# A change to a kernel

A Trainium2 kernel in Tile. Each change is traced through the code before it is run; then its result is given, and at the end why.

## The inputs

From the reference program:

~~~python
D_MODEL = 1024
BATCH = 1
SEQ = 1024
DEPTH = 1
POOL_WIDTH = D_MODEL // 2
POOL_GROUPS = 4
POOL_GROUP_DIM = POOL_WIDTH // POOL_GROUPS
POOL_WINDOWS = (2, 4, 8, 16)
ATTN_WIDTH = D_MODEL - POOL_WIDTH
N_DIFF_HEADS = 4
DIFF_HEAD_DIM = ATTN_WIDTH // (2 * N_DIFF_HEADS)
DIFF_V_DIM = 2 * DIFF_HEAD_DIM
IN_PROJ_WIDTH = POOL_WIDTH + 3 * ATTN_WIDTH
Q_BLOCK = 128
NUM_BUCKETS = 32
MAX_DISTANCE = 128
D_FF = 2816
CONV_WIDTH = 3
NORM_EPS = 1e-6
SUBLN_EPS = 1e-5
NEG_INF = -1e30
kernel_name = "hybrid_pool_diffattn_convffn"
_drawn_inputs = setup_inputs
def setup_inputs(seed: int = 0) -> dict:
    key = jax.random.key(seed)
    ks = jax.random.split(key, 20)
    f32 = jnp.float32
    nrm = lambda k, shape, s: jax.random.normal(k, shape, f32) * s
    return {
        "x": jax.random.normal(ks[0], (BATCH, SEQ, D_MODEL), f32),
        "norm_mix_g": 1.0 + nrm(ks[1], (DEPTH, D_MODEL), 0.02),
        "w_in": nrm(ks[2], (DEPTH, D_MODEL, IN_PROJ_WIDTH), D_MODEL ** -0.5),
        "pool_w": nrm(ks[3], (DEPTH, POOL_GROUPS, POOL_GROUP_DIM, POOL_GROUP_DIM), POOL_GROUP_DIM ** -0.5),
        "pool_scale": 1.0 + nrm(ks[4], (DEPTH, POOL_WIDTH), 0.1),
        "lambda_q1": nrm(ks[5], (DEPTH, DIFF_HEAD_DIM), 0.1),
        "lambda_k1": nrm(ks[6], (DEPTH, DIFF_HEAD_DIM), 0.1),
        "lambda_q2": nrm(ks[7], (DEPTH, DIFF_HEAD_DIM), 0.1),
        "lambda_k2": nrm(ks[8], (DEPTH, DIFF_HEAD_DIM), 0.1),
        "subln_g": 1.0 + nrm(ks[9], (DEPTH, DIFF_V_DIM), 0.02),
        "rel_bias": nrm(ks[10], (NUM_BUCKETS, N_DIFF_HEADS), 0.5),
        "w_out": nrm(ks[11], (DEPTH, D_MODEL, D_MODEL), D_MODEL ** -0.5),
        "norm_ffn_g": 1.0 + nrm(ks[12], (DEPTH, D_MODEL), 0.02),
        "ffn_w_in": nrm(ks[13], (DEPTH, D_MODEL, 2 * D_FF), D_MODEL ** -0.5),
        "ffn_conv_w": nrm(ks[14], (DEPTH, CONV_WIDTH, D_FF), CONV_WIDTH ** -0.5),
        "ffn_conv_b": nrm(ks[15], (DEPTH, D_FF), 0.01),
        "ffn_w_out": nrm(ks[16], (DEPTH, D_FF, D_MODEL), D_FF ** -0.5),
        "norm_final_g": 1.0 + nrm(ks[17], (D_MODEL,), 0.02),
    }
def setup_inputs(seed=0):
    import zlib
    import numpy as np
    out = dict(_drawn_inputs(seed))
    spreads = {}
    factors = {'lambda_q1': 60.075,
     'lambda_k2': 3.1,
     'subln_g': 5.376,
     'norm_ffn_g': 4.739,
     'ffn_conv_b': 26.335,
     'norm_final_g': 8.257}
    for name, (base, spread) in spreads.items():
        noise = np.random.default_rng([zlib.crc32(name.encode()), seed]).standard_normal(out[name].shape)
        drawn = base * np.exp(spread * noise) if base else spread * noise
        out[name] = __import__('jax').numpy.asarray(drawn.astype(out[name].dtype))
    for name, factor in factors.items():
        out[name] = (out[name] * factor).astype(out[name].dtype)
    return out
~~~

## The kernel

This version passes the check below.

~~~python
import math
from contextlib import ExitStack
import concourse.bass as bass
import concourse.tile as tile
from concourse import mybir
from concourse.masks import make_identity
from concourse._compat import with_exitstack
F32 = mybir.dt.float32
F32R = mybir.dt.float32r
AF = mybir.ActivationFunctionType
ALU = mybir.AluOpType
PSUM = bass.MemoryType.PSUM
P = 128
S = 1024
D = 1024
KC = D // P
NT = S // P
NH = 4
FF = 2816
NCT = FF // P
POOL_W = (2, 4, 8, 16)
EPS = 1e-6
SUB_EPS = 1e-5
LAM_INIT = 0.8 - 0.6 * math.exp(-0.3 * 0)
NEG = -1e30
TW = 384
DOWN = [3] * 6 + [4]
PRODUCTS = "1675243"
QK = 10
OUT_GROUPS = ((3, 2), (1, 0, 4), (5, 6, 7))
FIRST = ("q0", "k0", "v0")
LOADS = "x0 g x1 x2 q0 k0 s x3 v0"
SHARE = (5, 7)
PLAN = ("b0 a00 a01 q1 a02 k1 v1 a03 b1 p3 a10 q2 a11 a12 v2 a13 k2 p2 b2 a20 a21 q3 p0 a22 p1 a23 v3 k3 "
        "b3 a30 a31 a32 a33")
OUT_PLAN = "w0 x r00 r01 r02 r03 r04 r05 r06 r07 w1 r10 r11 r12 r13 r14 r15 r16 r17"
@with_exitstack
def trunk_kernel(ctx, tc, x, norm_mix_g, w_in, pool_w, rows, line, rel_bias, w_out, norm_ffn_g,
                 ffn_w_in, ffn_w_out, norm_final_g, onehot, out):
    nc = tc.nc
    x, out, w_in, w_out = x[0], out[0], w_in[0], w_out[0]
    ffn_w_in, ffn_w_out = ffn_w_in[0], ffn_w_out[0]
    scratch = nc.dram_tensor("bias_row", (NH, 512), F32).ap()
    act_d = nc.dram_tensor("act_rows", (FF, S), F32).ap()
    x1_d = nc.dram_tensor("x1_rows", (S, D), F32).ap()
    const = ctx.enter_context(tc.tile_pool(name="const", bufs=1))
    small = ctx.enter_context(tc.tile_pool(name="small", bufs=4))
    st_ws, st_slots, st_big, st_att = ExitStack(), ExitStack(), ExitStack(), ExitStack()
    slots = st_slots.enter_context(tc.tile_pool(name="slots", bufs=8))
    ws = st_ws.enter_context(tc.tile_pool(name="ws", bufs=2))
    big = st_big.enter_context(tc.tile_pool(name="big", bufs=4, side="right"))
    att = st_att.enter_context(tc.tile_pool(name="att", bufs=1))
    ps_a = ctx.enter_context(tc.tile_pool(name="ps_a", bufs=1, space=PSUM))
    def slot(dt, name):
        return slots.tile([P, S], dt, tag="y", name=name)
    def sc_ps(name):
        return ps_a.tile([P, 512], F32, tag="sc", bufs=3, name=name)
    def pv_ps(name):
        return ps_a.tile([P, 512], F32, tag="pv", bufs=1, name=name)
    def tp_ps(name):
        return ps_a.tile([P, 4, P], F32, tag="tp", bufs=2, name=name)
    def mm_ps(name):
        return ps_a.tile([P, 512], F32, tag="mm", bufs=2, name=name)
    def split(hi, lo, src, lo_eng=None):
        nc.scalar.copy(hi, src)
        (lo_eng or nc.gpsimd).tensor_tensor(lo, src, hi.bitcast(F32), op=ALU.subtract)
    def psplit(hi, lo, src):
        nc.scalar.copy(hi, src)
        nc.vector.tensor_tensor(lo, src, hi.bitcast(F32), op=ALU.subtract)
    def load_raw(src, name):
        if name in ("k0", "v0"):
            raw = slot(F32, f"raw_{name}").rearrange("p (k c) -> p k c", c=P)
        else:
            raw = ws.tile([P, KC, P], F32, tag="raw", bufs=1, name=f"raw_{name}")
        nc.sync.dma_start(raw, src)
        return raw
    def split_w(raw, name):
        if name == "v0":
            hi, lo = [slot(F32R, f"{n}_{name}").rearrange("p (k c) -> p k c", c=P) for n in ("whi", "wlo")]
        else:
            hi = ws.tile([P, KC, P], F32R, tag="whi", name=f"whi_{name}")
            lo = ws.tile([P, KC, P], F32R, tag="wlo", name=f"wlo_{name}")
        split(hi, lo, raw)
        return hi, lo
    def load_w(src, name):
        return split_w(load_raw(src, name), name)
    def newton(r, var, name):
        t = small.tile([P, 1], F32, tag="rt", name=f"rt_{name}")
        nc.vector.scalar_tensor_tensor(t, var, r, r, op0=ALU.mult, op1=ALU.mult)
        nc.vector.tensor_scalar(t, t, -0.5, 1.5, op0=ALU.mult, op1=ALU.add)
        r2 = small.tile([P, 1], F32, tag="rr", name=f"rr_{name}")
        nc.vector.tensor_tensor(r2, r, t, op=ALU.mult)
        return r2
    def row_rstd(src, sq, name):
        ss = small.tile([P, 1], F32, tag="ss", name=f"ss_{name}")
        nc.scalar.activation(sq, src, AF.Square, accum_out=ss)
        var = small.tile([P, 1], F32, tag="var", name=f"var_{name}")
        nc.vector.tensor_scalar(var, ss, 1.0 / D, EPS, op0=ALU.mult, op1=ALU.add)
        r = small.tile([P, 1], F32, tag="rs", name=f"rs_{name}")
        lg = small.tile([P, 1], F32, tag="lg", name=f"lg_{name}")
        nc.scalar.activation(lg, var, AF.Ln)
        nc.scalar.activation(r, lg, AF.Exp, scale=-0.5)
        return newton(r, var, name)
    def scale_rows(dst, src, r, g, share):
        if share:
            nc.vector.tensor_scalar(dst, src, r, None, op0=ALU.mult)
            nc.gpsimd.tensor_tensor(dst, dst, g, op=ALU.mult)
        else:
            nc.vector.scalar_tensor_tensor(dst, src, r, g, op0=ALU.mult, op1=ALU.mult)
    def to_channels(xn, hi, lo, t, name):
        for q in range(2):
            if name == "f" and q:
                tp = sc_ps(f"tp_{name}_{t}_{q}").rearrange("p (k c) -> p k c", c=P)
            else:
                tp = tp_ps(f"tp_{name}_{t}_{q}")
            for k in range(4):
                nc.tensor.transpose(tp[:, k, :], xn[:, (4 * q + k) * P:(4 * q + k + 1) * P], ident)
            psplit(hi[q][:, :, t * P:(t + 1) * P], lo[q][:, :, t * P:(t + 1) * P], tp)
    def mm3(ps, wh, wl, hh, hl, first, last):
        nc.tensor.matmul(ps, wh, hh, start=first, stop=False)
        nc.tensor.matmul(ps, wh, hl, start=False, stop=False)
        nc.tensor.matmul(ps, wl, hh, start=False, stop=last)
    nc.scalar.preload_act_table_set("natural_log_exp_and_others")
    ident = const.tile([P, P], F32, name="ident")
    make_identity(nc, ident)
    flip = const.tile([P, P], F32, name="flip")
    nc.gpsimd.memset(flip, 0.0)
    nc.gpsimd.affine_select(out=flip, in_=flip, compare_op=ALU.not_equal, fill=1.0, base=1 - P,
                            pattern=[[1, P]], channel_multiplier=1)
    ones = const.tile([P, P], F32R, name="ones")
    one_f = att.tile([P, P], F32, tag="vt", bufs=1, name="one_f")
    nc.vector.memset(one_f, 1.0)
    nc.vector.tensor_copy(ones, one_f)
    def w_in_src(c):
        return w_in[:, c * P:(c + 1) * P].rearrange("(k p) c -> p k c", p=P)
    def load_x(t):
        xt = att.tile([P, D], F32, tag="p", bufs=4, name=f"x_{t}")
        nc.sync.dma_start(xt, x[t * P:(t + 1) * P, :])
        return xt
    prow = att.tile([96, P], F32, tag="ln", bufs=3, name="prow")
    flat = att.tile([P, 276], F32, tag="ln", bufs=3, name="flat")
    lam_in = flat[:, 0:256].rearrange("p (j c) -> p j c", c=64)
    recfar = const.tile([P, 20], F32, name="recfar")
    rec_sb, far = recfar[:, 0:16], recfar[:, 16:20]
    rb = const.tile([33, NH], F32, name="rb")
    oh = att.tile([33, 512], F32, tag="ln", bufs=3, name="oh")
    def load_params():
        nc.vector.memset(rb[32:33, :], NEG)
        nc.sync.dma_start(rb[0:32, :], rel_bias)
        nc.sync.dma_start(oh, onehot)
        nc.sync.dma_start(flat, line.to_broadcast((P, 276)))
        nc.sync.dma_start(prow[0:93, :], rows)
    prm = const.tile([P, 96], F32, name="prm")
    gsub = const.tile([P, 1], F32, name="gsub")
    nlam = const.tile([P, 1], F32, name="nlam")
    def small_params():
        r_ps = sc_ps("r_ps")
        nc.tensor.matmul(r_ps[0:NH, :], rb, oh, start=True, stop=True)
        r_sb = att.tile([NH, 512], F32, tag="vt", bufs=1, name="r_sb")
        nc.vector.tensor_copy(r_sb, r_ps[0:NH, :])
        nc.sync.dma_start(scratch, r_sb)
        prm_ps = sc_ps("prm_ps")
        nc.tensor.transpose(prm_ps[:, 0:93], prow[0:93, :], ident[0:93, 0:93])
        nc.vector.tensor_copy(prm[:, 0:93], prm_ps[:, 0:93])
        nc.vector.tensor_scalar(gsub, prm[:, 92:93], 1.0 - LAM_INIT, None, op0=ALU.mult)
        nc.vector.tensor_copy(recfar, flat[:, 256:276])
        lam_s = const.tile([P, 2], F32, name="lam_s")
        lam_p = att.tile([P, 64], F32, tag="hank", bufs=1, name="lam_p")
        for j in range(2):
            nc.vector.tensor_tensor_reduce(lam_p, lam_in[:, 2 * j, :], lam_in[:, 2 * j + 1, :], 1.0, 0.0,
                                           ALU.mult, ALU.add, lam_s[:, j:j + 1])
        lam_e = const.tile([P, 2], F32, name="lam_e")
        nc.scalar.activation(lam_e, lam_s, AF.Exp)
        nc.vector.tensor_tensor(nlam, lam_e[:, 1:2], lam_e[:, 0:1], op=ALU.subtract)
        nc.vector.tensor_scalar(nlam, nlam, -LAM_INIT, None, op0=ALU.add)
    g_bc = att.tile([P, D], F32, tag="qk", bufs=QK, name="g_mix")
    hTh = [big.tile([P, 4, S], F32R, tag="h", name=f"hTh{q}") for q in range(2)]
    hTl = [big.tile([P, 4, S], F32R, tag="h", name=f"hTl{q}") for q in range(2)]
    def load_step(s):
        if s[0] == "x":
            xs[int(s[1])] = load_x(int(s[1]))
        elif s == "g":
            nc.sync.dma_start(g_bc, norm_mix_g.to_broadcast((P, D)))
        elif s == "s":
            load_params()
        else:
            first_raw[s] = load_raw(w_in_src(dict(q0=4, k0=8, v0=12)[s]), s)
    xs, first_raw, first_w, first_evac, first_ps = {}, {}, {}, {}, {}
    for s in LOADS.split():
        load_step(s)
    def first_bank(n, half):
        ps = (sc_ps if n == "v0" else mm_ps)(f"z_{n}_{half}")
        first_ps[n, half] = ps
        return ps
    def first_units(qt):
        half = qt // 2
        if half:
            if qt == 3:
                for n in FIRST:
                    proj_half(first_bank(n, 1), *first_w[n], 1)
                    with tc.high_priority():
                        first_evac[n](1, first_ps[n, 1])
            return
        for n in FIRST:
            if qt % 2 == 0:
                first_bank(n, half)
            ps = first_ps[n, half][:, (qt % 2) * 256:(qt % 2) * 256 + 256]
            wh, wl = first_w[n]
            cs = slice(qt * 256, qt * 256 + 256)
            for k in range(KC):
                mm3(ps, wh[:, k, :], wl[:, k, :], hTh[k // 4][:, k % 4, cs], hTl[k // 4][:, k % 4, cs],
                    k == 0, k == KC - 1)
            if qt % 2:
                with tc.high_priority():
                    first_evac[n](half, first_ps[n, half])
    SC = 64 ** -0.5
    def proj_half(ps, wh, wl, half):
        cs = slice(half * 512, half * 512 + 512)
        for k in range(KC):
            mm3(ps, wh[:, k, :], wl[:, k, :], hTh[k // 4][:, k % 4, cs], hTl[k // 4][:, k % 4, cs],
                k == 0, k == KC - 1)
    def inproj(c, name, evac):
        wh, wl = load_w(w_in_src(c), name)
        for half in range(2):
            ps = mm_ps(f"z_{name}_{half}")
            proj_half(ps, wh, wl, half)
            with tc.high_priority():
                evac(half, ps)
    def q_sink(h):
        q = [att.tile([P, S], F32R, tag="qk", bufs=QK, name=f"q{h}_{c}") for c in range(2)]
        def evac(half, ps):
            cs = slice(half * 512, half * 512 + 512)
            for c in range(2):
                hi = q[c][64 * c:64 * c + 64, cs]
                lo = q[c][64 - 64 * c:128 - 64 * c, cs]
                src = ps[64 * c:64 * c + 64, :]
                nc.scalar.mul(hi, src, SC)
                nc.vector.scalar_tensor_tensor(lo, src, SC, hi.bitcast(F32), op0=ALU.mult, op1=ALU.subtract)
        return q, evac
    def k_sink(h):
        kh = [(slot(F32R, f"kh{h}_{c}") if h == 1 else
               att.tile([P, S], F32R, tag="qk", bufs=QK, name=f"kh{h}_{c}")) for c in range(2)]
        kl = slot(F32R, f"kl{h}") if h == 1 else att.tile([P, S], F32R, tag="qk", bufs=QK, name=f"kl{h}")
        def evac(half, ps):
            cs = slice(half * 512, half * 512 + 512)
            for c in range(2):
                src = ps[64 * c:64 * c + 64, :]
                own = kh[c][64 * c:64 * c + 64, cs]
                nc.scalar.copy(own, src)
                nc.scalar.copy(kh[c][64 - 64 * c:128 - 64 * c, cs], src)
                nc.vector.tensor_tensor(kl[64 * c:64 * c + 64, cs], src, own.bitcast(F32), op=ALU.subtract)
        return (kh, kl), evac
    def v_sink(h):
        vh = att.tile([P, S], F32R, tag="qk", bufs=QK, name=f"vh{h}")
        if h == 1:
            vl = slot(F32R, f"vl{h}")
        else:
            vl = att.tile([P, S], F32R, tag="pl" if h == 3 else "qk", bufs=3 if h == 3 else QK, name=f"vl{h}")
        vh, vl = [a.rearrange("p (t e) -> p t e", e=P) for a in (vh, vl)]
        def evac(half, ps):
            vt = att.tile([P, 512], F32, tag="vt", bufs=1, name=f"vt{h}_{half}")
            nc.scalar.copy(vt, ps)
            tp = mm_ps(f"tpv{h}_{half}").rearrange("p (t e) -> p t e", e=P)
            for j in range(4):
                nc.tensor.transpose(tp[:, j, :], vt[:, j * P:(j + 1) * P], ident)
            psplit(vh[:, 4 * half:4 * half + 4, :], vl[:, 4 * half:4 * half + 4, :], tp)
        return (vh, vl), evac
    for t in range(NT):
        if t == 1:
            first_w.update({n: split_w(first_raw[n], n) for n in FIRST})
            q0, first_evac["q0"] = q_sink(0)
            k0, first_evac["k0"] = k_sink(0)
            v0, first_evac["v0"] = v_sink(0)
            small_params()
        if t not in xs:
            xs[t] = load_x(t)
        xt = xs[t]
        sq = att.tile([P, S], F32, tag="pl", bufs=3, name=f"sq_{t}")
        r = row_rstd(xt, sq, f"m{t}")
        scale_rows(xt, xt, r, g_bc, t in SHARE)
        with tc.high_priority():
            to_channels(xt, hTh, hTl, t, "m")
        if t % 2 == 1:
            first_units(t // 2)
    yT = [None] * 8
    def softmax_map(h, tb, i, c, q, kh, kl, s, negm, sums):
        w = (i + 1) * P
        near = P if i == 0 else (2 * P if i % 2 else 3 * P)
        ns = w - near
        chunks = [(ns, w)] + [(a, min(a + 512, ns)) for a in range(0, ns, 512)]
        mx = small.tile([P, 4], F32, tag="mx", bufs=6, name=f"mx{h}_{i}_{c}")
        for n, (a, b) in enumerate(chunks):
            o = sc_ps(f"s{h}_{i}_{c}_{n}")[:, 0:b - a]
            nc.tensor.matmul(o, q[c][:, i * P:(i + 1) * P], kh[c][:, a:b], start=True, stop=False)
            nc.tensor.matmul(o, q[c][64 * c:64 * c + 64, i * P:(i + 1) * P], kl[64 * c:64 * c + 64, a:b],
                             start=False, stop=True)
            if n == 0:
                nc.vector.tensor_tensor_reduce(s[:, a:b], o, tb[:, TW - near:], 1.0, -3.0e38,
                                               ALU.add, ALU.max, mx[:, 0:1])
            else:
                nc.vector.tensor_scalar(s[:, a:b], o, far[:, h:h + 1], mx[:, n - 1:n], op0=ALU.add,
                                        op1=ALU.max, accum_out=mx[:, n:n + 1])
        n = len(chunks) - 1
        nc.vector.tensor_scalar(negm[:, c:c + 1], mx[:, n:n + 1], -1.0, None, op0=ALU.mult)
        nc.scalar.activation(s[:, 0:w], s[:, 0:w], AF.Exp, bias=negm[:, c:c + 1], accum_out=sums[:, c:c + 1])
    def load_bias(h):
        tb = att.tile([P, TW], F32, tag="tb", bufs=1, name=f"tb{h}")
        hank = att.tile([P, TW], F32, tag="hank", bufs=1, name=f"hank{h}")
        nc.sync.dma_start(hank, bass.AP(scratch.tensor, scratch.offset + h * 512, [[1, P], [1, TW]]))
        hp = sc_ps(f"hp{h}")
        nc.tensor.matmul(hp[:, 0:TW], flip, hank, start=True, stop=True)
        nc.vector.tensor_copy(tb, hp[:, 0:TW])
        return tb
    def attention(h, j):
        tb, (q, kh, kl, vh, vl) = bias[h], qkv[h]
        if j == 0:
            yT[4 + h] = slot(F32, f"yT{4 + h}")
        y = yT[4 + h]
        a = []
        for i in (2 * j, 2 * j + 1):
            w = (i + 1) * P
            negm = small.tile([P, 2], F32, tag="negm", name=f"nm{h}_{i}")
            sums = small.tile([P, 2], F32, tag="sums", name=f"sm{h}_{i}")
            s = [att.tile([P, S], F32, tag="p", bufs=4, name=f"p{h}_{i}_{c}") for c in range(2)]
            for c in range(2):
                softmax_map(h, tb, i, c, q, kh, kl, s[c], negm, sums)
            r = small.tile([P, 2], F32, tag="rcp", name=f"rc{h}_{i}")
            nc.vector.reciprocal(r, sums)
            nc.vector.tensor_tensor(r[:, 1:2], r[:, 1:2], nlam, op=ALU.mult)
            nc.scalar.mul(s[1][:, 0:w], s[1][:, 0:w], r[:, 1:2])
            nc.vector.scalar_tensor_tensor(s[0][:, 0:w], s[0][:, 0:w], r[:, 0:1], s[1][:, 0:w],
                                           op0=ALU.mult, op1=ALU.add)
            if i % 2 == 0:
                nc.gpsimd.memset(s[0][:, w:w + P], 0.0)
            a.append(s[0])
        nk = 2 * j + 2
        pv = pv_ps(f"pv{h}_{j}")
        for kp in range(nk // 2):
            tp = tp_ps(f"tpa{h}_{j}_{kp}")
            for u in range(2):
                for v in range(2):
                    k = 2 * kp + u
                    nc.tensor.transpose(tp[:, 2 * u + v, :], a[v][:, k * P:(k + 1) * P], ident)
            ah = att.tile([P, 4, P], F32R, tag="ah", bufs=2, name=f"ah{h}_{j}_{kp}")
            al = att.tile([P, 4, P], F32R, tag="al", bufs=2, name=f"al{h}_{j}_{kp}")
            psplit(ah, al, tp)
            for u in range(2):
                k = 2 * kp + u
                mm3(pv[:, 0:256], vh[:, k, :], vl[:, k, :], ah[:, 2 * u:2 * u + 2, :],
                    al[:, 2 * u:2 * u + 2, :], k == 0, k == nk - 1)
        nc.scalar.copy(y[:, j * 256:(j + 1) * 256], pv[:, 0:256])
        if j % 2:
            cs = slice((j // 2) * 512, (j // 2) * 512 + 512)
            n = f"{h}_{j}"
            sq = att.tile([P, 512], F32, tag="ln", bufs=3, name=f"sq{n}")
            nc.scalar.activation(sq, y[:, cs], AF.Square)
            sh = att.tile([P, 512], F32R, tag="ah", bufs=2, name=f"sqh{n}")
            sl = att.tile([P, 512], F32R, tag="al", bufs=2, name=f"sql{n}")
            split(sh, sl, sq)
            ss = pv_ps(f"ss{n}")
            nc.tensor.matmul(ss, ones, sh, start=True, stop=False)
            nc.tensor.matmul(ss, ones, sl, start=False, stop=True)
            var = att.tile([P, 512], F32, tag="ln", bufs=3, name=f"va{n}")
            nc.vector.tensor_scalar(var, ss, 1.0 / P, SUB_EPS, op0=ALU.mult, op1=ALU.add)
            r = att.tile([P, 512], F32, tag="ln", bufs=3, name=f"r{n}")
            nc.scalar.activation(r, var, AF.Ln)
            nc.scalar.activation(r, r, AF.Exp, scale=-0.5)
            nc.vector.tensor_tensor(sq, r, r, op=ALU.mult)
            nc.vector.scalar_tensor_tensor(sq, sq, -0.5, var, op0=ALU.mult, op1=ALU.mult)
            nc.vector.scalar_tensor_tensor(r, sq, 1.5, r, op0=ALU.add, op1=ALU.mult)
            nc.vector.scalar_tensor_tensor(y[:, cs], y[:, cs], gsub, r, op0=ALU.mult, op1=ALU.mult)
    def pooling(g):
        w = POOL_W[g]
        pw = att.tile([P, TW], F32, tag="hank", bufs=1, name=f"pw{g}")[:, 0:P]
        nc.sync.dma_start(pw, pool_w[0, g])
        pwh = att.tile([P, P], F32R, tag="pwh", bufs=1, name=f"pwh{g}")
        pwl = att.tile([P, P], F32R, tag="pwl", bufs=1, name=f"pwl{g}")
        split(pwh, pwl, pw)
        z = att.tile([P, S], F32, tag="pl", bufs=3, name=f"z{g}")
        inproj(g, f"p{g}", lambda half, ps: nc.scalar.copy(z[:, half * 512:half * 512 + 512], ps))
        cur, sh, free = z, 1, None
        while sh < w:
            nxt = free or att.tile([P, S], F32, tag="pl", bufs=3, name=f"s{g}_{sh}")
            nc.vector.tensor_copy(nxt[:, 0:sh], cur[:, 0:sh])
            nc.vector.tensor_tensor(nxt[:, sh:], cur[:, sh:], cur[:, 0:S - sh], op=ALU.add)
            free = cur if cur is not z else None
            cur, sh = nxt, sh * 2
        fix = att.tile([P, 16], F32, tag="fix", bufs=1, name=f"fix{g}")
        nc.vector.tensor_tensor(fix[:, 0:w], cur[:, 0:w], rec_sb[:, 0:w], op=ALU.mult)
        nc.vector.scalar_tensor_tensor(cur, cur, 1.0 / w, z, op0=ALU.mult, op1=ALU.subtract)
        nc.vector.tensor_tensor(cur[:, 0:w], fix[:, 0:w], z[:, 0:w], op=ALU.subtract)
        ph = att.tile([P, S], F32R, tag="pl", bufs=3, name=f"ph{g}")
        pl = att.tile([P, S], F32R, tag="pl", bufs=3, name=f"plo{g}")
        split(ph, pl, cur)
        y = yT[g] = slot(F32, f"yT{g}")
        for half in range(2):
            cs = slice(half * 512, half * 512 + 512)
            yp = tp_ps(f"yp{g}_{half}").rearrange("p a b -> p (a b)")
            mm3(yp, pwh, pwl, ph[:, cs], pl[:, cs], True, True)
            nc.vector.tensor_scalar(y[:, cs], yp, prm[:, 88 + g:89 + g], None, op0=ALU.mult)
    bias = {}
    qkv = {h: [None] * 5 for h in range(NH)}
    qkv[0] = [q0, k0[0], k0[1], v0[0], v0[1]]
    def step(op, n, j):
        if op == "q":
            qkv[n][0], ev = q_sink(n)
            inproj(4 + n, f"q{n}", ev)
        elif op == "k":
            qkv[n][1:3], ev = k_sink(n)
            inproj(8 + n, f"k{n}", ev)
        elif op == "v":
            qkv[n][3:5], ev = v_sink(n)
            inproj(12 + n, f"v{n}", ev)
        elif op == "b":
            bias[n] = load_bias(n)
        elif op == "p":
            pooling(n)
        else:
            attention(n, j)
    for s in PLAN.split():
        step(s[0], int(s[1]), int(s[2:] or 0))
    st_big.close()
    wide = ctx.enter_context(tc.tile_pool(name="wide", bufs=14, side="right"))
    def u_tile(dt, name):
        return wide.tile([P, S], dt, tag="u", name=name)
    def e_tile(dt, name):
        return wide.tile([P, S], dt, tag="e", bufs=2, name=name)
    x1 = []
    def load_x1():
        for t in range(NT):
            xt = u_tile(F32, f"x1_{t}")
            nc.sync.dma_start(xt, x[t * P:(t + 1) * P, :])
            x1.append(xt)
    def split_y(k):
        yh, yl = u_tile(F32R, f"yh{k}"), u_tile(F32R, f"yl{k}")
        split(yh, yl, yT[k])
        return yh, yl
    def out_weights(gi):
        wo = []
        for n, k in enumerate(OUT_GROUPS[gi]):
            raw = att.tile([P, D], F32, tag="pl", bufs=3, name=f"wo_{k}")
            nc.sync.dma_start(raw, w_out[k * P:(k + 1) * P, :])
            if gi == 0 or n == 2:
                wh = ws.tile([P, D], F32R, tag="whi", name=f"woh_{k}")
                wl = ws.tile([P, D], F32R, tag="wlo", name=f"wol_{k}")
            else:
                wh, wl = slot(F32R, f"woh_{k}"), slot(F32R, f"wol_{k}")
            split(wh, wl, raw)
            wo.append(split_y(k) + (wh, wl))
        return wo
    def out_weights_last():
        wo = []
        home = (("e", 2, wide), ("rw", 2, mid), ("st", 2, mid))
        for (tag, bufs, pool), k in zip(home, OUT_GROUPS[2]):
            raw = mid.tile([P, D], F32, tag="cv", bufs=2, name=f"wo_{k}")
            nc.sync.dma_start(raw, w_out[k * P:(k + 1) * P, :])
            wh, wl = [pool.tile([P, D], F32R, tag=tag, bufs=bufs, name=f"wo{n}_{k}") for n in "hl"]
            split(wh, wl, raw)
            wo.append(split_y(k) + (wh, wl))
        return wo
    def out_rows(gi, wo, t):
        ts = slice(t * P, (t + 1) * P)
        for half in range(2):
            cs = slice(half * 512, half * 512 + 512)
            ps = mm_ps(f"o_{gi}_{t}_{half}")
            for n, (yh, yl, wh, wl) in enumerate(wo):
                nc.tensor.matmul(ps, yh[:, ts], wh[:, cs], start=n == 0, stop=False)
                nc.tensor.matmul(ps, yh[:, ts], wl[:, cs], start=False, stop=False)
                nc.tensor.matmul(ps, yl[:, ts], wh[:, cs], start=False, stop=n == len(wo) - 1)
            nc.vector.tensor_tensor(x1[t][:, cs], x1[t][:, cs], ps, op=ALU.add)
    wo = {}
    for s in OUT_PLAN.split():
        if s[0] == "w":
            wo[int(s[1])] = out_weights(int(s[1]))
        elif s[0] == "x":
            load_x1()
        else:
            out_rows(int(s[1]), wo[int(s[1])], int(s[2]))
    st_att.close()
    mid = ctx.enter_context(tc.tile_pool(name="mid", bufs=1, side="right"))
    g_bc2 = mid.tile([P, D], F32, tag="gt", name="g_ffn")
    nc.sync.dma_start(g_bc2, norm_ffn_g.to_broadcast((P, D)))
    wo[2] = out_weights_last()
    st_ws.close()
    st_slots.close()
    h2 = ctx.enter_context(tc.tile_pool(name="h2", bufs=14))
    BLOCKS = ("b11", "b21", "b22", "t1", "t2", "t3", "t4")
    bh = {b: h2.tile([P, 4, 512], F32R, tag="h2", name=f"{b}h") for b in BLOCKS}
    bl = {b: h2.tile([P, 4, 512], F32R, tag="h2", name=f"{b}l") for b in BLOCKS}
    def norm2(t):
        xt = x1[t]
        ss = small.tile([P, 2], F32, tag="ss2", name=f"ssf_{t}")
        junk = pv_ps(f"junk_{t}")
        for half in range(2):
            nc.scalar.activation(junk, xt[:, half * 512:half * 512 + 512], AF.Square,
                                 accum_out=ss[:, half:half + 1])
        nc.scalar.dma_start(x1_d[t * P:(t + 1) * P, :], xt)
        var = small.tile([P, 1], F32, tag="var", name=f"varf_{t}")
        nc.vector.tensor_scalar(var, ss[:, 0:1], 1.0 / D, EPS, op0=ALU.mult, op1=ALU.add)
        nc.vector.scalar_tensor_tensor(var, ss[:, 1:2], 1.0 / D, var, op0=ALU.mult, op1=ALU.add)
        r = small.tile([P, 1], F32, tag="rs", name=f"rsf_{t}")
        lg = small.tile([P, 1], F32, tag="lg", name=f"lgf_{t}")
        nc.scalar.activation(lg, var, AF.Ln)
        nc.scalar.activation(r, lg, AF.Exp, scale=-0.5)
        r = newton(r, var, f"f{t}")
        nc.vector.scalar_tensor_tensor(xt, xt, r, g_bc2, op0=ALU.mult, op1=ALU.mult)
    def to_block(src, b, j):
        tp = (sc_ps if b[0] == "t" else tp_ps)(f"tp_{b}_{j}")
        if b[0] == "t":
            tp = tp.rearrange("p (k c) -> p k c", c=P)
        for k in range(4):
            nc.tensor.transpose(tp[:, k, :], src[:, k * P:(k + 1) * P], ident)
        psplit(bh[b][:, :, j * P:(j + 1) * P], bl[b][:, :, j * P:(j + 1) * P], tp)
    def pair_blocks(j):
        xe, xo = x1[2 * j], x1[2 * j + 1]
        e0, e1, o0, o1 = xe[:, 0:512], xe[:, 512:1024], xo[:, 0:512], xo[:, 512:1024]
        ta = mid.tile([P, S], F32, tag="cv", bufs=2, name=f"ta{j}")
        tb = mid.tile([P, S], F32, tag="cv", bufs=2, name=f"tb{j}")
        t1, t2, t3, t4 = ta[:, 0:512], ta[:, 512:1024], tb[:, 0:512], tb[:, 512:1024]
        eng = nc.vector if j == NT // 2 - 1 else nc.gpsimd
        eng.tensor_tensor(t1, o0, e0, op=ALU.subtract)
        nc.gpsimd.tensor_tensor(t3, o1, o0, op=ALU.subtract)
        eng.tensor_tensor(t2, o1, t1, op=ALU.subtract)
        eng.tensor_tensor(t4, e1, t2, op=ALU.subtract)
        to_block(o1, "b22", j)
        for b, src in (("t1", t1), ("t3", t3), ("t2", t2), ("t4", t4)):
            to_block(src, b, j)
    for t in range(NT):
        out_rows(2, wo[2], t)
        norm2(t)
        with tc.high_priority():
            if t % 2 == 0:
                to_block(x1[t][:, 0:512], "b11", t // 2)
                to_block(x1[t][:, 512:1024], "b21", t // 2)
            else:
                pair_blocks(t // 2)
    def blocks(t):
        return t.rearrange("p (b k c) -> p b k c", b=2, c=P)
    def up_weights(ct):
        raw = []
        for n, c in (("u", NCT + ct), ("g", ct)):
            r = mid.tile([P, KC * P], F32, tag="rw", bufs=2, name=f"r{n}{ct}")
            src = ffn_w_in[:, c * P:(c + 1) * P].rearrange("(k p) c -> p k c", p=P)
            nc.sync.dma_start(r.rearrange("p (k c) -> p k c", c=P), src)
            raw.append(r)
        u, g = raw
        a11, a12, a21, a22 = u[:, 0:512], u[:, 512:1024], g[:, 0:512], g[:, 512:1024]
        sa = mid.tile([P, S], F32, tag="st", bufs=2, name=f"sa{ct}")
        sb = mid.tile([P, S], F32, tag="st", bufs=2, name=f"sb{ct}")
        s1, s2, s3, s4 = sa[:, 0:512], sa[:, 512:1024], sb[:, 0:512], sb[:, 512:1024]
        nc.gpsimd.tensor_tensor(s1, a21, a22, op=ALU.add)
        nc.vector.tensor_tensor(s2, s1, a11, op=ALU.subtract)
        nc.vector.tensor_tensor(s4, a12, s2, op=ALU.subtract)
        nc.gpsimd.tensor_tensor(s3, a11, a21, op=ALU.subtract)
        uh, ul = u_tile(F32R, f"uh{ct}"), u_tile(F32R, f"ul{ct}")
        split(uh, ul, u)
        gt = u_tile(F32R, f"gt{ct}")
        split(gt[:, 0:512], gt[:, 512:1024], a22, nc.vector)
        sh = []
        for n, t in (("a", sa), ("b", sb)):
            h, l = u_tile(F32R, f"s{n}h{ct}"), u_tile(F32R, f"s{n}l{ct}")
            split(h, l, t, nc.vector)
            sh.append((blocks(h), blocks(l)))
        (ah, al), (bh_, bl_), (uh, ul), gb = sh[0], sh[1], (blocks(uh), blocks(ul)), blocks(gt)
        return {"1": (uh[:, 0], ul[:, 0], "b11"), "2": (uh[:, 1], ul[:, 1], "b21"), "3": (bh_[:, 1], bl_[:, 1], "b22"),
                "4": (gb[:, 0], gb[:, 1], "t4"), "5": (ah[:, 0], al[:, 0], "t1"), "6": (ah[:, 1], al[:, 1], "t2"),
                "7": (bh_[:, 0], bl_[:, 0], "t3")}
    def product(ps, op, start):
        wh, wl, b = op
        for k in range(4):
            for n, (w, h) in enumerate(((wh, bh[b]), (wh, bl[b]), (wl, bh[b]))):
                nc.tensor.matmul(ps, w[:, k, :], h[:, k, :], start=start and k == 0 and n == 0,
                                 stop=k == 3 and n == 2, skip_group_check=not start)
    def token_half(t, a):
        return t.rearrange("p (j a c) -> p a j c", a=2, c=P)[:, a]
    def ffn_up(ct, w):
        p1 = mm_ps(f"p1_{ct}")
        p6 = sc_ps(f"p6_{ct}")
        p7 = tp_ps(f"p7_{ct}").rearrange("p a b -> p (a b)")
        bank = {"1": p1, "2": p1, "6": p6, "5": p6, "3": p6, "7": p7, "4": p7}
        ea, eb = e_tile(F32, f"ea{ct}"), e_tile(F32, f"eb{ct}")
        e1, u2, u4 = ea[:, 0:512], eb[:, 0:512], eb[:, 512:1024]
        g = mid.tile([P, S], F32, tag="gt", name=f"g{ct}")
        cv = mid.tile([P, S], F32, tag="cv", bufs=2, name=f"cv{ct}")
        v3 = lambda t: t.rearrange("p (j c) -> p j c", c=P)
        for n in PRODUCTS:
            product(bank[n], w[n], n in "167")
            if n == "1":
                nc.scalar.copy(e1, p1)
            elif n == "6":
                nc.vector.tensor_tensor(p6, e1, p6, op=ALU.add)
                nc.scalar.copy(u2, p6)
            elif n == "5":
                nc.scalar.copy(u4, p6)
                nc.vector.tensor_tensor(token_half(g, 1), v3(u4), v3(p7), op=ALU.add)
            elif n == "4":
                nc.vector.tensor_tensor(token_half(g, 0), v3(u2), v3(p7), op=ALU.add)
                c0, c1, c2 = [prm[:, j * NCT + ct:j * NCT + ct + 1] for j in range(3)]
                nc.scalar.activation(cv, g, AF.Identity, bias=prm[:, 66 + ct:67 + ct], scale=c2)
                nc.vector.scalar_tensor_tensor(cv[:, 1:S], g[:, 0:S - 1], c1, cv[:, 1:S],
                                               op0=ALU.mult, op1=ALU.add)
                nc.vector.scalar_tensor_tensor(cv[:, 2:S], g[:, 0:S - 2], c0, cv[:, 2:S],
                                               op0=ALU.mult, op1=ALU.add)
                nc.scalar.activation(cv, cv, AF.Silu)
        for a, ps in ((0, p1), (1, p6)):
            nc.vector.tensor_tensor(token_half(cv, a), token_half(cv, a), v3(ps), op=ALU.mult)
        nc.scalar.dma_start(act_d[ct * P:(ct + 1) * P, :], cv)
    w_next = up_weights(0)
    for ct in range(NCT):
        w_now = w_next
        if ct + 1 < NCT:
            w_next = up_weights(ct + 1)
        ffn_up(ct, w_now)
    xr = []
    def load_x1_back():
        for t in range(NT):
            xt = u_tile(F32, f"xr_{t}")
            nc.vector.tensor_copy(xt[:, 0:1], last_w)
            nc.sync.dma_start(xt, x1_d[t * P:(t + 1) * P, :])
            xr.append(xt)
    def pair_of(src, name, tag, eng):
        raw = mid.tile([P, S], F32, tag=tag, bufs=2, name=f"r{name}")
        nc.sync.dma_start(raw, src)
        t = h2.tile([P, 2, S], F32R, tag="h2", name=name)
        split(t[:, 0, :], t[:, 1, :], raw, eng)
        return t[:, 0, :], t[:, 1, :]
    def finish(t):
        o = u_tile(F32, f"o_{t}")
        pool_path = t % 2 == 0
        if pool_path:
            xg = u_tile(F32, f"xg_{t}")
            nc.gpsimd.tensor_tensor(xg, xr[t], g_bc3, op=ALU.mult)
        ss = small.tile([P, 2], F32, tag="ss2", name=f"ss2_{t}")
        for half in range(2):
            cs = slice(half * 512, half * 512 + 512)
            nc.scalar.activation(o[:, cs], xr[t][:, cs], AF.Square, accum_out=ss[:, half:half + 1])
        var = small.tile([P, 1], F32, tag="var", name=f"varl_{t}")
        nc.vector.tensor_scalar(var, ss[:, 0:1], 1.0 / D, EPS, op0=ALU.mult, op1=ALU.add)
        nc.vector.scalar_tensor_tensor(var, ss[:, 1:2], 1.0 / D, var, op0=ALU.mult, op1=ALU.add)
        sd = small.tile([P, 1], F32, tag="lg", name=f"sd_{t}")
        nc.scalar.activation(sd, var, AF.Sqrt)
        r = small.tile([P, 1], F32, tag="rs", name=f"rsl_{t}")
        nc.vector.reciprocal(r, sd)
        r = newton(r, var, f"l{t}")
        if pool_path:
            nc.scalar.mul(o, xg, r)
            nc.sync.dma_start(out[t * P:(t + 1) * P, :], o)
            return
        for half in range(2):
            cs = slice(half * 512, half * 512 + 512)
            nc.vector.scalar_tensor_tensor(o[:, cs], xr[t][:, cs], r, g_bc3[:, cs], op0=ALU.mult, op1=ALU.mult)
            nc.sync.dma_start(out[t * P:(t + 1) * P, cs], o[:, cs])
    def ffn_down(ops, gi, last):
        for t in range(NT):
            ts = slice(t * P, (t + 1) * P)
            for half in range(2):
                cs = slice(half * 512, half * 512 + 512)
                ps = sc_ps(f"fo_{gi}_{t}_{half}")
                for n, (ah, al, wh, wl) in enumerate(ops):
                    nc.tensor.matmul(ps, ah[:, ts], wh[:, cs], start=n == 0, stop=False)
                    nc.tensor.matmul(ps, ah[:, ts], wl[:, cs], start=False, stop=False)
                    nc.tensor.matmul(ps, al[:, ts], wh[:, cs], start=False, stop=n == len(ops) - 1)
                nc.vector.tensor_tensor(xr[t][:, cs], xr[t][:, cs], ps, op=ALU.add)
            if last:
                finish(t)
    g_bc3 = mid.tile([P, D], F32, tag="gt", name="g_fin")
    nc.sync.dma_start(g_bc3, norm_final_g.unsqueeze(0).to_broadcast((P, D)))
    last_w = w_now["3"][0][:, 0, 0:1].bitcast(F32)
    ct = 0
    for gi, n in enumerate(DOWN):
        ops = []
        for c in range(ct, ct + n):
            rows = slice(c * P, (c + 1) * P)
            ops.append(pair_of(act_d[rows, :], f"a{c}", "st", nc.vector)
                       + pair_of(ffn_w_out[rows, :], f"w{c}", "rw", nc.gpsimd))
        ct += n
        if gi == 0:
            load_x1_back()
        if gi == 2:
            warm = small.tile([P, 1], F32, tag="warm", bufs=1, name="warm")
            nc.scalar.activation(warm, xr[0][:, 0:1], AF.Sqrt, bias=1.0, scale=0.0)
        ffn_down(ops, gi, gi == len(DOWN) - 1)
_OUTS = [((1, 1024, 1024), 'float32')]
def _tables():
    import numpy as np
    onehot = np.zeros((33, 512), np.float32)
    for m in range(512):
        n = TW - 1 - m
        if n < 0:
            onehot[32, m] = 1.0
        elif n < 16:
            onehot[n, m] = 1.0
        else:
            b = 16 + int(np.float32(np.log(np.float32(n) / np.float32(16.0))) / np.float32(math.log(8.0))
                         * np.float32(16.0))
            onehot[min(b, 31), m] = 1.0
    rec = (np.float32(1.0) / np.arange(1, 17, dtype=np.float32)).reshape(1, 16)
    return onehot, rec
def _arrays(a):
    import numpy as np
    onehot, rec = _tables()
    a = {n: np.asarray(v) for n, v in a.items()}
    rows = np.concatenate([a[n].reshape(-1, P) for n in ('ffn_conv_w', 'ffn_conv_b', 'pool_scale', 'subln_g')])
    line = np.concatenate([a[n].reshape(1, -1) for n in ('lambda_q1', 'lambda_k1', 'lambda_q2', 'lambda_k2')]
                          + [rec, a['rel_bias'][31:32]], axis=1)
    return [('x', a['x']), ('norm_mix_g', a['norm_mix_g']), ('w_in', a['w_in']), ('pool_w', a['pool_w']),
            ('rows', rows), ('line', line), ('rel_bias', a['rel_bias']), ('w_out', a['w_out']),
            ('norm_ffn_g', a['norm_ffn_g']), ('ffn_w_in', a['ffn_w_in']), ('ffn_w_out', a['ffn_w_out']),
            ('norm_final_g', a['norm_final_g']), ('onehot', onehot)]
def kernel(**inputs):
    import numpy as _np
    import concourse.bacc as _bacc
    import concourse.tile as _tile
    from concourse import mybir as _mybir
    from concourse.bass_utils import run_bass_kernel_spmd as _run
    nc = _bacc.Bacc("TRN2", target_bir_lowering=False, num_devices=1)
    arrays, args = {}, []
    for name, a in _arrays(inputs):
        a = _np.ascontiguousarray(a)
        arrays[f"in_{name}_dram"] = a
        args.append(nc.dram_tensor(f"in_{name}_dram", a.shape, _mybir.dt.from_np(a.dtype), kind="ExternalInput").ap())
    for i, (shape, dtype) in enumerate(_OUTS):
        dt = _mybir.dt.from_np(_np.dtype(dtype))
        args.append(nc.dram_tensor(f"out_{i}_dram", shape, dt, kind="ExternalOutput").ap())
    with _tile.TileContext(nc, schedule_with_timeline_sim=True) as tc:
        trunk_kernel(tc, *args)
    r = _run(nc, [arrays], core_ids=[0])
    return r.results[0]["out_0_dram"]
~~~

## The check

Each version is built for the chip and then run in the instruction-level simulator with its race detector on. The run must end, and the outputs must be finite and agree with the reference within bounds. A version can fail by a data race, a semaphore race, a deadlock, NaN or inf, wrong values, a read of memory that it has not written, or a refusal by the build. The simulator fills memory that was never written with NaN and refuses most reads of bytes that still belong to an earlier tile. Tile gives a tile its slot at its first write; tiles of one tag take their slots in the order in which the code first writes them, while other ready work may be reordered; a deadlock over slots is found when the kernel is built.

## Change 1, to the kernel above

~~~diff
--- before.py
+++ after.py
@@ -33,7 +33,7 @@
 SHARE = (5, 7)
 PLAN = ("b0 a00 a01 q1 a02 k1 v1 a03 b1 p3 a10 q2 a11 a12 v2 a13 k2 p2 b2 a20 a21 q3 p0 a22 p1 a23 v3 k3 "
         "b3 a30 a31 a32 a33")
-OUT_PLAN = "w0 x r00 r01 r02 r03 r04 r05 r06 r07 w1 r10 r11 r12 r13 r14 r15 r16 r17"
+OUT_PLAN = "w0 r00 r01 r02 r03 r04 r05 r06 r07 w1 r10 r11 r12 r13 r14 r15 r16 r17 w2"
 @with_exitstack
 def trunk_kernel(ctx, tc, x, norm_mix_g, w_in, pool_w, rows, line, rel_bias, w_out, norm_ffn_g,
                  ffn_w_in, ffn_w_out, norm_final_g, onehot, out):
@@ -420,46 +420,38 @@
     for s in PLAN.split():
         step(s[0], int(s[1]), int(s[2:] or 0))
     st_big.close()
-    wide = ctx.enter_context(tc.tile_pool(name="wide", bufs=14, side="right"))
+    st_att.close()
+    wide = ctx.enter_context(tc.tile_pool(name="wide", bufs=10, side="right"))
+    mid = ctx.enter_context(tc.tile_pool(name="mid", bufs=2, side="right"))
     def u_tile(dt, name):
         return wide.tile([P, S], dt, tag="u", name=name)
+    def x_tile(dt, name):
+        return wide.tile([P, S], dt, tag="x", bufs=4, name=name)
     def e_tile(dt, name):
         return wide.tile([P, S], dt, tag="e", bufs=2, name=name)
-    x1 = []
-    def load_x1():
-        for t in range(NT):
-            xt = u_tile(F32, f"x1_{t}")
-            nc.sync.dma_start(xt, x[t * P:(t + 1) * P, :])
-            x1.append(xt)
-    def split_y(k):
-        yh, yl = u_tile(F32R, f"yh{k}"), u_tile(F32R, f"yl{k}")
-        split(yh, yl, yT[k])
-        return yh, yl
+    x1 = [None] * NT
     def out_weights(gi):
         wo = []
         for n, k in enumerate(OUT_GROUPS[gi]):
-            raw = att.tile([P, D], F32, tag="pl", bufs=3, name=f"wo_{k}")
+            raw = e_tile(F32, f"wo_{k}")
             nc.sync.dma_start(raw, w_out[k * P:(k + 1) * P, :])
-            if gi == 0 or n == 2:
+            if gi == 2:
+                wh, wl = [mid.tile([P, D], F32R, tag="st", name=f"wo{c}_{k}") if n == 2 else
+                          u_tile(F32R, f"wo{c}_{k}") for c in "hl"]
+            elif gi == 0 or n == 2:
                 wh = ws.tile([P, D], F32R, tag="whi", name=f"woh_{k}")
                 wl = ws.tile([P, D], F32R, tag="wlo", name=f"wol_{k}")
             else:
                 wh, wl = slot(F32R, f"woh_{k}"), slot(F32R, f"wol_{k}")
             split(wh, wl, raw)
-            wo.append(split_y(k) + (wh, wl))
-        return wo
-    def out_weights_last():
-        wo = []
-        home = (("e", 2, wide), ("rw", 2, mid), ("st", 2, mid))
-        for (tag, bufs, pool), k in zip(home, OUT_GROUPS[2]):
-            raw = mid.tile([P, D], F32, tag="cv", bufs=2, name=f"wo_{k}")
-            nc.sync.dma_start(raw, w_out[k * P:(k + 1) * P, :])
-            wh, wl = [pool.tile([P, D], F32R, tag=tag, bufs=bufs, name=f"wo{n}_{k}") for n in "hl"]
-            split(wh, wl, raw)
-            wo.append(split_y(k) + (wh, wl))
+            yh, yl = [(e_tile if k == 6 else u_tile)(F32R, f"y{c}{k}") for c in "hl"]
+            split(yh, yl, yT[k], nc.vector if gi == 2 else nc.gpsimd)
+            wo.append((yh, yl, wh, wl))
         return wo
     def out_rows(gi, wo, t):
         ts = slice(t * P, (t + 1) * P)
+        xt = x1[t] = x_tile(F32, f"x1_{gi}_{t}")
+        nc.sync.dma_start(xt, (x1_d if gi else x)[ts, :])
         for half in range(2):
             cs = slice(half * 512, half * 512 + 512)
             ps = mm_ps(f"o_{gi}_{t}_{half}")
@@ -467,20 +459,17 @@
                 nc.tensor.matmul(ps, yh[:, ts], wh[:, cs], start=n == 0, stop=False)
                 nc.tensor.matmul(ps, yh[:, ts], wl[:, cs], start=False, stop=False)
                 nc.tensor.matmul(ps, yl[:, ts], wh[:, cs], start=False, stop=n == len(wo) - 1)
-            nc.vector.tensor_tensor(x1[t][:, cs], x1[t][:, cs], ps, op=ALU.add)
+            nc.vector.tensor_tensor(xt[:, cs], xt[:, cs], ps, op=ALU.add)
+        if gi < 2:
+            nc.scalar.dma_start(x1_d[ts, :], xt)
     wo = {}
     for s in OUT_PLAN.split():
         if s[0] == "w":
             wo[int(s[1])] = out_weights(int(s[1]))
-        elif s[0] == "x":
-            load_x1()
         else:
             out_rows(int(s[1]), wo[int(s[1])], int(s[2]))
-    st_att.close()
-    mid = ctx.enter_context(tc.tile_pool(name="mid", bufs=1, side="right"))
-    g_bc2 = mid.tile([P, D], F32, tag="gt", name="g_ffn")
+    g_bc2 = mid.tile([P, D], F32, tag="gt", bufs=1, name="g_ffn")
     nc.sync.dma_start(g_bc2, norm_ffn_g.to_broadcast((P, D)))
-    wo[2] = out_weights_last()
     st_ws.close()
     st_slots.close()
     h2 = ctx.enter_context(tc.tile_pool(name="h2", bufs=14))
@@ -554,11 +543,11 @@
         nc.gpsimd.tensor_tensor(s3, a11, a21, op=ALU.subtract)
         uh, ul = u_tile(F32R, f"uh{ct}"), u_tile(F32R, f"ul{ct}")
         split(uh, ul, u)
-        gt = u_tile(F32R, f"gt{ct}")
+        gt = x_tile(F32R, f"gt{ct}")
         split(gt[:, 0:512], gt[:, 512:1024], a22, nc.vector)
         sh = []
         for n, t in (("a", sa), ("b", sb)):
-            h, l = u_tile(F32R, f"s{n}h{ct}"), u_tile(F32R, f"s{n}l{ct}")
+            h, l = (u_tile if n == "a" else x_tile)(F32R, f"s{n}h{ct}"), u_tile(F32R, f"s{n}l{ct}")
             split(h, l, t, nc.vector)
             sh.append((blocks(h), blocks(l)))
         (ah, al), (bh_, bl_), (uh, ul), gb = sh[0], sh[1], (blocks(uh), blocks(ul)), blocks(gt)
@@ -580,7 +569,7 @@
         bank = {"1": p1, "2": p1, "6": p6, "5": p6, "3": p6, "7": p7, "4": p7}
         ea, eb = e_tile(F32, f"ea{ct}"), e_tile(F32, f"eb{ct}")
         e1, u2, u4 = ea[:, 0:512], eb[:, 0:512], eb[:, 512:1024]
-        g = mid.tile([P, S], F32, tag="gt", name=f"g{ct}")
+        g = mid.tile([P, S], F32, tag="gt", bufs=1, name=f"g{ct}")
         cv = mid.tile([P, S], F32, tag="cv", bufs=2, name=f"cv{ct}")
         v3 = lambda t: t.rearrange("p (j c) -> p j c", c=P)
         for n in PRODUCTS:
@@ -625,10 +614,10 @@
         split(t[:, 0, :], t[:, 1, :], raw, eng)
         return t[:, 0, :], t[:, 1, :]
     def finish(t):
-        o = u_tile(F32, f"o_{t}")
+        o = x_tile(F32, f"o_{t}")
         pool_path = t % 2 == 0
         if pool_path:
-            xg = u_tile(F32, f"xg_{t}")
+            xg = e_tile(F32, f"xg_{t}")
             nc.gpsimd.tensor_tensor(xg, xr[t], g_bc3, op=ALU.mult)
         ss = small.tile([P, 2], F32, tag="ss2", name=f"ss2_{t}")
         for half in range(2):
@@ -663,7 +652,7 @@
                 nc.vector.tensor_tensor(xr[t][:, cs], xr[t][:, cs], ps, op=ALU.add)
             if last:
                 finish(t)
-    g_bc3 = mid.tile([P, D], F32, tag="gt", name="g_fin")
+    g_bc3 = mid.tile([P, D], F32, tag="gt", bufs=1, name="g_fin")
     nc.sync.dma_start(g_bc3, norm_final_g.unsqueeze(0).to_broadcast((P, D)))
     last_w = w_now["3"][0][:, 0, 0:1].bitcast(F32)
     ct = 0
~~~

### Trace

1. The diff, hunk by hunk.
- `OUT_PLAN`: drops "x", adds "w2" after "r17".
- Pools: `st_att.close()` moves before `wide`; `wide` goes from bufs=14 to 10; `mid` opens here with bufs=2; new `x_tile` uses tag "x", bufs=4; `x1` becomes a list of None.
- `out_weights`: raw moves from att "pl" (3) to tag "e" (2); group 2 is merged in, with wo5, wo6 in "u", wo7 in mid "st", and y6h, y6l in "e"; group 2's y split uses `nc.vector`.
- `out_rows`: loads x or `x1_d` into an "x" tile for each row block, and stores to `x1_d` for groups 0 and 1.
- Plan loop: `load_x1` and `out_weights_last` are gone; "gt" gets bufs=1 in three places.
- `up_weights`: gt and sbh move to "x".
- `finish`: o moves to "x", xg to "e".

2. Does the space still fit? "wide" held 14 u + 2 e = 16 tiles of 4 KiB; it now holds 10 u + 4 x + 2 e = 16 tiles, the same 64 KiB. "mid" holds gt 1, cv 2, rw 2, st 2 = 7 tiles, 28 KiB, as before. The tight phase, with `h2` at 14 x 8 = 112 KiB, has the same sum as the version that passed. In the out-projection phase `slots` (32 KiB) and `ws` (20 KiB) sit beside 92 KiB, since "att" has closed. No growth.

3. Are the pool closings in stack order? On the left, `slots`, `ws` and `att` were entered in that order, and `att` closes first, then `ws`, then `slots`. On the right, `big` closes before `wide` and `mid` open. The order nests.

4. Groups 0 and 1 in tag "e". Group 0 writes raw3 and raw2; each is released once its split into wh and wl has been read. Group 1 writes raw1, raw0 and raw4, each waiting only for an earlier split. No y tile of these groups is in "e", because of `e_tile if k == 6 else u_tile`. These five advance.

5. Groups 0 and 1 in tags "u" and slots. Group 0 puts four y tiles in "u", group 1 six: ten in all, which fits bufs=10 even with none released. In `slots`, eight yT tiles fill eight slots; yT3 and yT2 leave after group 0's splits and give room to woh_1 and wol_1; yT1 leaves after its split and gives room to woh_0; wol_0 waits for yT0's split, which itself needs only u tiles 7 and 8 and reads yT0. That split does not need wol_0, and ready work may pass blocked work, so this chain closes.

6. Group 2 in tag "e", by hand. `OUT_GROUPS[2]` is (5, 6, 7), and each trip of `out_weights(2)` runs raw, then the wh/wl split, then the y split. The order of first writes in "e" is:
- k=5: raw wo_5. y5h, y5l go to "u".
- k=6: raw wo_6, then yh6, then yl6, from `(e_tile if k == 6 else u_tile)`.
- k=7: raw wo_7. y7h, y7l go to "u".
So "e" receives wo_5, wo_6, yh6, yl6, wo_7, with two slots.

7. Who frees which slot? Give wo_5 slot 0 and wo_6 slot 1. The split of wo_5 reads it for the last time and frees slot 0; yh6 takes it. The split of wo_6 frees slot 1; yl6 takes it. Then `raw = e_tile(F32, f"wo_7")` and its `nc.sync.dma_start` need a slot, and both are held by yh6 and yl6.

8. When do yh6 and yl6 leave? Their readers are the matmuls of `out_rows(2, wo[2], t)`: `yh[:, ts]` and `yl[:, ts]` for n=1, at t=0 through 7, two halves each. The last reader is at t=7. Can those sixteen halves run before wo_7 arrives? Each half's accumulation group ends with n=2, k=7, whose rhs is `wh`, split from wo_7. The bank is `mm_ps`, bufs=2, and is freed only when `tensor_tensor(xt[:, cs], xt[:, cs], ps, op=ALU.add)` has read the finished group. At t=0 both halves take the two banks and stop before n=2; t=1 has no bank. Hence t=7 is never reached, whatever the scheduling order.

9. The cycle, then: wo_7's load waits for a slot of yh6 or yl6; those wait for the t=7 matmuls; those wait for the t=0 group to finish; that needs wh of k=7, which is split from wo_7. Could wo_7 be written earlier and so escape? Tiles of one tag are first written in code order, so wo_7 cannot overtake yh6 and yl6. Could an earlier version of the home apply? The removed `out_weights_last` loaded raw into mid "cv" and kept y6 in "u", so that loop had no such dependence; the merged form creates it.

10. The remaining places. For group 2, "u" gets wo5h/l, y5h/l, wo6h/l and y7h/l, eight tiles, after groups 0 and 1 release theirs. "st" gets wo7h/l, two slots; they are next taken by `sa0`, `sb0` after the out rows. `pair_blocks` reads `x1[2j]` and `x1[2j+1]`, two of four "x" slots, so that ring moves.

11. The `x1_d` round trip: group 0 stores rows on the scalar queue, group 1 loads them on sync, group 1 stores, group 2 loads, and `norm2` stores again. The Trainium skill, in its DMA page, says that DMAs are ordered only by waiting on the completion semaphore. The accesses all go through one tensor, which Tile's access history tracks, so the waits are generated; no race follows from the printed lines.

12. Other new operands: `nc.vector.tensor_tensor` for group 2's low part reads SBUF yT and y hi, legal for that engine. In `finish`, xg in "e" alternates in two slots and o rotates over four, each freed by its own store.

13. Weighing. The slot cycle on "e" holds on every schedule and sits in the out projection; it is found when the kernel is built, before any value exists. Nothing else found precedes it. The forecast is that the build reports a deadlock over the slots of tag "e" at wo_7.

Verdict before the run: it deadlocks (chance of passing: 3 in 100).

### Result

The version deadlocked.

~~~text
DeadlockException: Deadlock detected!
Tile ru1_4455 (needed by I-4456, InstDMACopy from kernel.py::533) is waiting for a slot of tag 'rw' of pool 'mid' (bufs=2); all of that tag's slots are held by rg0_4432, ru0_4430.
Tile o_2_1_0_3932 (needed by I-3933, InstMatmult from kernel.py::459) is waiting for a slot of tag 'mm' of pool 'ps_a' (bufs=2); all of that tag's slots are held by o_2_0_0_3876, o_2_0_1_3887.
Tile wo_7_3843 (needed by I-3844, InstDMACopy from kernel.py::437) is waiting for a slot of tag 'e' of pool 'wide' (bufs=2); all of that tag's slots are held by yh6_3839, yl6_3840.
Tile x1_2_4_4152 (needed by I-4153, InstDMACopy from kernel.py::454) is waiting for a slot of tag 'x' of pool 'wide' (bufs=4); all of that tag's slots are held by x1_2_0_3874, x1_2_1_3930, x1_2_2_4013, x1_2_3_4069.
If the tiles on a line above must be live at the same time, raise bufs= for their tag or give some of them another tag.
  line 714, in kernel: with _tile.TileContext(nc, schedule_with_timeline_sim=True) as tc:
~~~

## Trying a fix

Steps 6 to 9 found this fault. The message's `wo_7_3843` lacks a slot of tag 'e' (bufs=2), held by `yh6_3839` and `yl6_3840`. The patch must write every group 2 raw before any long-lived "e" tile, so k=7, the last trip, takes that home.

~~~diff
--- before.py
+++ after.py
@@ -445,5 +445,5 @@
                 wh, wl = slot(F32R, f"woh_{k}"), slot(F32R, f"wol_{k}")
             split(wh, wl, raw)
-            yh, yl = [(e_tile if k == 6 else u_tile)(F32R, f"y{c}{k}") for c in "hl"]
+            yh, yl = [(e_tile if k == 7 else u_tile)(F32R, f"y{c}{k}") for c in "hl"]
             split(yh, yl, yT[k], nc.vector if gi == 2 else nc.gpsimd)
             wo.append((yh, yl, wh, wl))
~~~

Tag "e" now gets wo_5, wo_6, wo_7, yh7, yl7. wo_7 waits for the split of wo_5, yh7 for that of wo_6, yl7 for that of wo_7; none waits for a matmul. Group 2 still puts eight tiles in "u", and pool sizes stay. The first `ea` and `eb` wait only for the out rows. The remaining risk is a race or deadlock further on that the build has not yet reached, around `x1_d` or the "x" ring; both look sound. Chance of passing: 90 in 100.

The patched version passed the check.

The run confirms that with `k == 7` the build completes and the check passes; the patched version was not run on a chip. It cures the fault for the check, keeps the whole change and adds no wait between instructions that the change meant to overlap.

"The patch must write every group 2 raw" first is too strong: `y6` in 'u', ten tiles for ten slots, would also break the cycle. "None waits for a matmul" holds for group 2's matmuls only.

## Why change 1 failed

The rule, stated under "The check", is that tiles of one tag are first written in code order and that a deadlock over slots is found at the build. So a staging tile must not find every slot of its tag held by operands that are released only through that staging tile's data. Before the change, group 2 loaded its raw weights into 'cv' of `mid` and kept its y tiles in 'u', so none of those raw loads queued behind an operand that needed its data.

On a chip. The build stops while the instructions are being ordered, so no program exists and nothing reaches a chip.

The trace in hindsight. Steps 6 to 9 decided it. Recounts agree: 16 tiles in 'wide', 7 in 'mid', eight group 2 tiles in 'u' before and after the patch, sixteen halves.

One step is false. Step 12 says of `xg` and `o` "each freed by its own store". `xg` is never stored; its last reader is `nc.scalar.mul(o, xg, r)`.

The `x1_d` round trip of step 11 and the slot chain of step 5 stand in the patched version, which passed the check; for the round trip, that settles it for the checker only.

To carry over. When a loop that loads staging tiles is merged with one that makes long-lived operands, list the first writes per tag in code order, count them against the tag's slots, and check that no later staging tile finds every slot of its tag held by operands whose last readers need that staging tile's data.
